# A change to a kernel

A Trainium2 kernel in raw Bass. Each change is traced through the code before it is run; then its result is given, and at the end why.

## The inputs

From the reference program:

~~~python
D_MODEL = 1024
BATCH = 1
SEQ = 512
DEPTH = 2
N_A = DEPTH // 2
N_B = DEPTH - N_A
PLE_DIM = 256
N_HEADS = 16
HEAD_DIM = 64
ROPE_DIM = 32
QK_DIM = HEAD_DIM + ROPE_DIM
Q_LORA = 384
KV_LORA = 256
MIX_WIDTH = N_HEADS * HEAD_DIM
MLA_IN = Q_LORA + KV_LORA + ROPE_DIM + MIX_WIDTH
SB_IN = 2 * MIX_WIDTH
ROPE_THETA = 10000.0
Q_BLOCK = 128
EPS = 1e-6
N_A_LAYERS = DEPTH // 2
N_B_LAYERS = DEPTH - N_A_LAYERS
CHUNK = 128
A_EXPAND = 2
A_WIDTH = A_EXPAND * D_MODEL
A_GROUPS = 16
A_GROUP_DIM = A_WIDTH // A_GROUPS
N_Q_HEADS = D_MODEL // HEAD_DIM
N_KV_HEADS = max(1, N_Q_HEADS // 8)
Q_PER_KV = N_Q_HEADS // N_KV_HEADS
B_WIDTH = N_Q_HEADS * HEAD_DIM
KV_WIDTH = N_KV_HEADS * HEAD_DIM
WINDOW = 128
EPS_2 = 1e-5
_drawn_inputs = setup_inputs
def setup_inputs(seed=0):
    out = dict(first_inputs(seed))
    for name, value in second_inputs(seed + 1).items():
        if name != "x":
            out[name + "_2"] = value
    return out
def setup_inputs(seed=0):
    import zlib
    import numpy as np
    out = dict(_drawn_inputs(seed))
    spreads = {}
    factors = {'mla_ln_g': 8.0,
     'mla_q_norm_g': 8.0,
     'mla_kv_norm_g': 8.0,
     'mla_q_head_g': 8.0,
     'mla_k_head_g': 8.0,
     'kv_ln_g': 8.0,
     'sb_ln_g': 8.0,
     'a_norm_g_2': 8.0,
     'a_ln_g_2': 31.36,
     'a_ln_b_2': 28.855,
     'a_bs_2': 8.0,
     'kv_norm_g_2': 23.258,
     'b_kv_2': 19.404,
     'b_norm_g_2': 21.512,
     'b_bq_2': 8.0,
     'b_sinks_2': 182.264,
     'final_norm_g_2': 20.359}
    for name, (base, spread) in spreads.items():
        noise = np.random.default_rng([zlib.crc32(name.encode()), seed]).standard_normal(out[name].shape)
        drawn = base * np.exp(spread * noise) if base else spread * noise
        out[name] = __import__('jax').numpy.asarray(drawn.astype(out[name].dtype))
    for name, factor in factors.items():
        out[name] = (out[name] * factor).astype(out[name].dtype)
    return out
~~~

## The kernel

This version passes the check below. Parts that the changes do not touch are left out, as marked.

~~~python
import numpy as np
from contextlib import ExitStack
import concourse.bass as bass
from concourse import mybir
F32 = mybir.dt.float32
F32R = mybir.dt.float32r
I32 = mybir.dt.int32
ALU = mybir.AluOpType
ACT = mybir.ActivationFunctionType
AX = mybir.AxisListType
P = 128
T = 512
MB = T // P
D = 1024
KD = D // P
HEADS = 16
PAIRS = HEADS // 2
HD = 64
ROPE = 32
QK = HD + ROPE
# ... lines 21 to 30 left out
KEY_COL = [0, 512, 896, 1152]
QRY_BANK = [(2, 0), (2, 128), (1, 0), (0, 0)]
QRY_COL = [0, 128, 384, 768]
TRI = 1280
PIECES = [([(1, 512, 384), (2, 896, 384)], 512, TRI), ([(0, 0, 512)], 0, 512)]
def constants():
# ... lines 37 to 56 left out
    at, cols = 0, {}
# ... lines 58 to 87 left out
def build(nc, ctx, ins, out, cols):
    sems = {}
    def S(name):
        if name not in sems:
            sems[name] = ctx.enter_context(nc.semaphore(name))
        return sems[name]
    base = 16512
    at = [base]
# ... lines 96 to 104 left out
    at[0] = (at[0] + 63) // 64 * 64
# ... lines 106 to 110 left out
    sg = keep("sg", [P, KD, T])
    tmp = [keep(f"tmp{s}", [P, T]) for s in range(2)]
    SGM = at[0]
    sgm = [keep(f"sgm{s}", [P, T]) for s in range(2)]
# ... lines 115 to 133 left out
    assert at[0] <= nc.sbuf_usable_end
    def put(name, shape, kb, dt=F32, of=None):
        off = (R2 if of is None else of) + int(kb * 1024)
        assert of is not None or off + int(np.prod(shape[1:])) * 4 <= R2 + R2_SIZE, name
        return nc.alloc_sbuf_tensor_at(name, shape, dt, offset=off)
    ps = [nc.alloc_psum_tensor(f"ps{b}", [P, T], F32) for b in range(8)]
# ... lines 140 to 142 left out
    masks = put("masks", [P, nmask], 12)
    p_tok = put("p_tok", [P, MB, PLE], 0, of=SGM)
    pTh, pTl = put("pTh", [P, 2, T], 52, F32R), put("pTl", [P, 2, T], 56, F32R)
    pe_out = [put("pe_out0", [P, KD, T], 0, of=SG), put("pe_out1", [P, KD, T], 32)]
    pTh0, pTl0 = put("pTh0", [P, 2, T], 36, F32R), put("pTl0", [P, 2, T], 40, F32R)
    cqh, cql = put("cqh", [P, 5, T], 0, F32R), put("cql", [P, 5, T], 10, F32R)
    q_tok = put("q_tok", [P, MB, HEADS * QK], 20)
    kv_tok = put("kv_tok", [P, PAIRS, MB, 4 * HD], 44)
    o_m = put("o_m", [P, PAIRS, 2 * T], 44, F32R)
# ... lines 152 to 163 stand in the diff
    head_g = put("head_g", [P, 2, QK], 76)
    rope_b = [put(f"rope_b{s}", [P, MB, ROPE], 84.5 + 0.5 * s) for s in range(2)]
    kT_sh = put("kT_sh", [P, KD, T], 32)
    v_sh = put("v_sh", [P, MB, D], 48)
    qT_sb = put("qT_sb", [P, KD, T], 64)
    k_both = [put(f"k_both{s}", [P, T], 12 + 2 * s, F32R) for s in range(2)]
    q_both = [put(f"q_both{s}", [P, T], 28 + 2 * s, F32R) for s in range(2)]
    q_low = [put("q_low", [P, T], 26, F32R), nc.alloc_sbuf_tensor_at("q_low1", [P, T], F32R, offset=SGM - 2048)]
    KQ = k_both, q_both, q_low
    k_both0 = [put(f"k_both0{s}", [P, T], 2 * s, F32R, of=SGM) for s in range(2)]
    q_both0 = [put(f"q_both0{s}", [P, T], 4 + 2 * s, F32R, of=SGM) for s in range(2)]
    q_low0 = [put("q_low0", [P, T], 8, F32R, of=SGM), q_low[1]]
    KQ0 = k_both0, q_both0, q_low0
    k_both1 = [put(f"k_both1{s}", [P, T], 25 + 2 * s, F32R, of=base) for s in range(2)]
    q_both1 = [put(f"q_both1{s}", [P, T], 32 + 32 * s, F32R) for s in range(2)]
    q_low1 = [put("q_low10", [P, T], 29, F32R, of=base), q_low[1]]
    KQ1 = k_both1, q_both1, q_low1
    def head_rows(s, other=False):
        return slice(HD * (s ^ other), HD * (s ^ other) + HD)
    v_pair2 = put("v_pair2", [P, MB, P], 10)
    sp = [put(f"sp{s}", [P, TRI], 5 * s) for s in range(2)]
    sp_h, sp_l = put("sp_h", [P, TRI], 16, F32R), put("sp_l", [P, TRI], 21, F32R)
    sp_0 = [put("sp_00", [P, TRI], 80), put("sp_01", [P, TRI], 0, of=base)]
    sp_h0 = [put(f"sp_h0{s}", [P, TRI], 5 + 10 * s, F32R, of=base) for s in range(2)]
    sp_l0 = [put(f"sp_l0{s}", [P, TRI], 10 + 10 * s, F32R, of=base) for s in range(2)]
# ... lines 189 to 229 left out
    q_ss, k_ss = little(HEADS, MB), little(HEADS, MB)
    mx, nb, ssum, rsum, esink = little(MB), little(MB), little(MB), little(MB), little(MB)
# ... lines 232 to 253 left out
    first_item, n_items = {}, 0
    for name, n in (("p0", 2), ("h_mla", 8), ("latent", 5), ("o_mla", 8), ("x0", 8), ("h_kv", 8), ("h_sb", 8), ("o_sb", 8),
                    ("p1", 2), ("x1", 8), ("h_g", 8), ("y", 16), ("h_bq", 8), ("h_bkv", 8), ("o_b", 8)):
        first_item[name] = n_items
# ... lines 258 to 299 left out
    lin, loads, n_groups = {}, [], 0
# ... lines 301 to 306 left out
        lin[L.name] = L
        L.load0, L.group0 = len(loads), n_groups
        L.read, L.read0 = read_by.get(L.name, (L.name + "_read", 0))
# ... lines 310 to 377 left out
    def _(pe):
# ... lines 379 to 382 left out
        def group(L, g, i=None, before={}):
            G = L.group0 + g
            for l, last in ((0, "o_read"), (1, "o2_read")):
                if G == lin[f"out{l}"].group0 + 1:
                    pe.wait_ge(S(last), HEADS)
# ... lines 388 to 393 left out
            if G == lin["b_out"].group0 + 1:
                pe.wait_ge(S("ow_read"), HEADS)
# ... lines 396 to 399 left out
            if G in norm_bank:
                pe.wait_ge(S("rstd_ok"), norm_bank[G])
            banks = ps[4 * (G % 2):4 * (G % 2) + 4]
            if G >= 2:
                pe.wait_ge(S(group_read[G - 2][0]), group_read[G - 2][1] + (0 if i is None else 8 * i))
# ... lines 405 to 412 left out
            for k in range(L.kt):
                r = L.load0 + g * L.lpg + k // 2
                if k % 2 == 0:
                    pe.wait_ge(S("lo_ready"), (r + 1) + (0 if i is None else 2 * L.lpg * i))
                pe.wait_ge(S("act_lo"), L.items[k] + 1)
# ... lines 418 to 449 left out
        def norm(r, G):
            bank = ps[4 * ((G + 1) % 2) + 3]
            def sums():
                pe.wait_ge(S(group_read[G - 1][0]), group_read[G - 1][1])
# ... lines 454 to 471 left out
        def x_columns(a, b):
            def do():
                if a == 0:
                    pe.wait_ge(S("gains_ok"), 2)
                    pe.wait_ge(S("act_lo"), 2)
# ... lines 477 to 512 left out
        def to_T(s, ring, sem, bank=6):
            for m in range(MB):
                t = pe.transpose(ps[bank][0:QK, m * P:(m + 1) * P], ring[s][:, m, :], ident)
            t.then_inc(S(sem), 1)
        def mla_q(h, s):
            pe.wait_ge(S("qk_ring"), 2 * h + 2)
            pe.wait_ge(S("kT_ok"), h)
            if h > 2:
                pe.wait_ge(S("o_read"), h - 2)
            to_T(s, q_ring, "qT_done")
        def mla_k(h, s):
            pe.wait_ge(S("qT_ok"), h + 1)
            to_T(s, k_ring, "kT_done")
        def mla_scores(h, s, first):
            pe.wait_ge(S("kT_ok"), h + 1)
            if not first:
                pe.wait_ge(S("exp_done"), MB * h)
            for j in reversed(range(MB)):
                b, c = QRY_BANK[j]
                n = (j + 1) * P
                pe.matmul(ps[b][:, c:c + n], qT[s][0:QK, j * P:(j + 1) * P], kT[s][0:QK, 0:n],
                          start=j != 0, stop=False, skip_group_check=True)
                pe.matmul(ps[b][:, c + j * P:c + n], ident_r[:, :], causal_r[:, :], start=False, stop=True, skip_group_check=True)\
# ... lines 536 to 543 stand in the diff
                    b, c = KEY_BANK[j]
# ... lines 545 to 560 stand in the diff
            mla_scores(h, s, first)
            if first:
                pe.wait_ge(S(group_read[G + 3][0]), group_read[G + 3][1])
            if not last:
                mla_q(h + 1, 1 - s)
            if i < PAIRS - 1:
                mla_gate_tile(lin["mla_gate1"], i, 7, 4 * s, 4 * s + 2)
            if not last:
                mla_k(h + 1, 1 - s)
# ... lines 570 to 576 stand in the diff
        def first_head():
            pe.wait_ge(S(group_read[G + 2][0]), group_read[G + 2][1])
            pe.wait_ge(S("masks_ok"), 5)
            pe.wait_ge(S("qk_ring"), 2)
            to_T(0, q_ring, "qT_done", 3)
            to_T(0, k_ring, "kT_done", 2)
        linear("kv_up", late={1: first_head})
        for h in range(HEADS):
            mla_step(h, h % 2, h // 2)
        def on_the_way(l):
            assert lin[f"out{l}"].group0 % 2 == 0
            def spatial_weights():
                pe.wait_ge(S("o2_read"), HEADS)
                pe.wait_ge(S("src_ready"), source(first_item["p1"] + 1))
                pe.wait_ge(S("ws_in"), 16)
                for g in range(GROUPS):
                    t = pe.transpose(ps[4 + g // 4][:, (g % 4) * P:(g % 4 + 1) * P], ws_tok[:, g, :], ident)
                    if g % 4 == 3:
# ... lines 595 to 602 stand in the diff
        linear("sh_v")
        linear("sb_gate")
        def sb_scores(s, kq):
            kb, qb, ql = kq[0][s], kq[1][s], kq[2][s]
            for j in reversed(range(MB)):
                b, c = KEY_BANK[j]
                n = T - j * P
                bank = ps[3 * s + b]
                kk, qq = slice(j * P, (j + 1) * P), slice(j * P, T)
                pe.matmul(bank[:, c:c + n], kb[:, kk], qb[:, qq], start=j != 2, stop=False, skip_group_check=True)
                pe.matmul(bank[:, c:c + n], kb[:, kk], ql[:, qq], start=False, stop=False, skip_group_check=True)
                t = pe.matmul(bank[:, c:c + P], ident_r[:, :], strict_r[:, :], start=False, stop=False, skip_group_check=True)
                if j < 2:
                    t.then_inc(S("z_done"), 1)
        def sb_tails(h, s, first=False):
            _, sp_h, sp_l = soft_parts(s, first)
            for j in reversed(range(MB)):
# ... lines 620 to 629 left out
        def sb_values(h, s, pair):
            pe.wait_ge(S("a_done"), h + 1)
            pe.wait_ge(S("v2_ok"), pair + 1)
# ... lines 633 to 638 left out
        def sb_step(h, s, pair, scores=True):
# ... lines 640 to 646 left out
        G = lin["sb_q"].group0
        assert G % 2 == 0
        def q_tile(j, a, b):
            L = lin["sb_q2"]
            r = L.load0 + j
            if a == 0:
                pe.wait_ge(S("lo_ready"), r + 1)
                if j < 2:
                    pe.wait_ge(S(group_read[G - 1][0]), group_read[G - 1][1])
# ... lines 656 to 694 left out
        def ws_sums():
            G = lin["g_v"].group0
            pe.wait_ge(S("ws_ok"), 4)
            pe.wait_ge(S(group_read[G][0]), group_read[G][1])
# ... lines 699 to 718 left out
        G = lin["b_q1"].group0
        assert G % 2 == 0
        def keys_and_q():
            pe.wait_ge(S(group_read[G - 1][0]), group_read[G - 1][1])
# ... lines 723 to 752 left out
        def win_values(h, s, e, first=False):
# ... lines 754 to 761 left out
        def win_q(i, bank=W_Q):
# ... lines 763 to 782 left out
        def win_step(h):
            i, s = h // 2, h % 2
            gate = i + 1 < PAIRS
# ... lines 786 to 813 left out
        pe.wait_ge(S("wexp_done"), HEADS)
        linear("b_out", before={1: lambda: win_values(HEADS - 1, 1, 1)})
        for k in range(KD):
            pe.wait_ge(S("fin_ready"), k + 1)
            if k % 4 == 0:
                G = lin["b_out"].group0 + k // 4
                pe.wait_ge(S(group_read[G][0]), group_read[G][1])
            if k == 5:
                for n, (sem, count, t) in enumerate((("acc_done", 7 * 4 + 6, acc), ("sq_done", 8 * 4 + 8, sq[1]))):
                    pe.wait_ge(S(sem), count)
                    for m in range(MB):
                        last = pe.matmul(result_bank(3, 1)[:, T - MB + m:T - MB + m + 1], t[:, m * P:(m + 1) * P], ones[:, 0:1],
                                         start=n == m == 0, stop=n == 1, skip_group_check=True)
                last.then_inc(S("norm_done"), 1)
# ... lines 828 to 832 left out
    def _(act):
        link = Chain(act, S("act_chain"))
# ... lines 835 to 839 left out
        def split(r, i=None):
# ... lines 841 to 847 left out
            act.activation(slab(w_hi[r % 2], L, nk, w), slab(stage[r % 4], L, nk, w), ACT.Copy).then_inc(S("hi_ready"), 1)
        def hi(s):
# ... lines 850 to 854 left out
            else:
                act.wait_ge(S("src_ready"), source(s))
                act.activation(h, src, ACT.Copy).then_inc(S("act_hi"), 1)
        def used(name):
            act.wait_ge(S("ring_used"), end_load(name))
        def group_done(L, g, i=None):
            act.wait_ge(S("ring_used"), L.load0 + (g + 1) * L.lpg + (0 if i is None else i * 2 * L.lpg))
        def linear(name, read=None, extra=(), first=None, further=False, near=False):
# ... lines 863 to 903 left out
        def silu_gate(L, g, n, bank):
            k = 4 * g + n
            act.wait_ge(S(L.read), k + 1)
            act.activation(sg[:, k, :], sg[:, k, :], ACT.Silu).then_inc(S("sg_ready"), 1)
        def copy_to(t):
            def read(L, g, n, bank):
                act.activation(chunk(t, 4 * g + n), bank[:, :], ACT.Copy).then_inc(S(L.read), 1)
# ... lines 911 to 929 left out
        for k in range(2):
            act.wait_ge(S("p_T"), k + 1)
            act.activation(pTh0[:, k, :], ps[4 + k][:, :], ACT.Copy).then_inc(S("act_hi"), 1)
# ... lines 933 to 944 left out
        def the_masks():
            act.wait_ge(S("masks_in"), 16)
            m0 = cols["neg_tri"][0]
            for t, name in ((neg_tri_r, "neg_tri"), (causal_r, "causal"), (strict_r, "strict_t"), (window_r, "window")):
                a, b = cols[name]
                act.activation(t[:, :], masks[:, a - m0:b - m0], ACT.Copy).then_inc(S("masks_ok"), 1)
            act.wait_ge(S("cst_in"), 16)
            act.activation(ident_r[:, :], ident, ACT.Copy).then_inc(S("masks_ok"), 1)
# ... lines 953 to 960 left out
        def latent_squares(rows):
            for m in rows:
                for (a, b), to in (((0, Q_LORA), lat_ss[:, m:m + 1]), ((Q_LORA, Q_LORA + KV_LORA), lat_ss[:, MB + m:MB + m + 1]),
                                   ((Q_LORA + KV_LORA, 672), kr_ss[:, m, :])):
                    last = act.activation(lat_sq[:, m, a:b], proj[:, m, a:b], ACT.Square, accum_out=to)
            last.then_inc(S("lat_sq"), 1)
# ... lines 967 to 974 left out
        act.activation(sgm[0][:, :], sgm[0][:, :], ACT.Silu).then_inc(S("sg_ready"), 1)
# ... lines 976 to 992 left out
        def k_squares(g):
            act.wait_ge(S("kv_up_read"), MB * (g + 1))
            step = lin["q_up"].n + g
            act.wait_ge(S("tok_red"), step)
            for a in range(2):
                t = act.activation(sq_tok[:, :, 2 * a * HD:2 * (a + 1) * HD].rearrange("p m (s d) -> p m s d", s=2),
                                   kv_tok[:, 2 * g + a, :, :].rearrange("p m (s c) -> p m s c", s=2)[:, :, :, 0:HD], ACT.Square)
            t.then_inc(S("tok_sq"), 1)
        act.wait_ge(S("kr_ok"), 1)
        linear("q_up", q_read)
        def head_T(h, s, sem, to, g, ok, bank=6):
            act.wait_ge(S(sem), h + 1)
            if not (isinstance(h, int) and h < 2):
                act.wait_ge(S("s_done"), MB * (h - 1))
            act.activation(to[s][0:QK, :], ps[bank][0:QK, :], ACT.Identity, scale=gain(g, 0, QK)).then_inc(S(ok), 1)
        def first_head():
            head_T(0, 0, "qT_done", qT, "q", "qT_ok", 3)
            head_T(0, 0, "kT_done", kT, "k", "kT_ok", 2)
        linear("kv_up", kv_read, [nothing, lambda: act.preload_act_table_set("exp_and_others"), nothing, first_head], near=True)
        def probs(h, s, first=False, between=None):
            if not first:
                act.wait_ge(S("pT_done"), h)
            for r, j in enumerate(reversed(range(MB))):
                if r == (1 if first else 2) and between:
                    between()
                act.wait_ge(S("nb_done"), MB * h + (r + 1 if j > 1 else MB))
                b, c = QRY_BANK[j]
                n = (j + 1) * P
# ... lines 1021 to 1031 stand in the diff
        def mla_tanh(j):
# ... lines 1033 to 1064 stand in the diff
            return read
        def sigmoid(l, r, after):
            def read(L, g, n, bank):
                k = 4 * g + n
                if k >= 2:
                    act.wait_ge(S("x_new"), 8 * r + k - 1)
                act.activation(sgm[k % 2][:, :], bank[:, :], ACT.Sigmoid).then_inc(S(L.read), 1)
                if k:
                    hi(first_item[after] + k - 1)
                    square(r, k - 1)
            return read
        def rest_of_layer(l, r, after):
# ... lines 1077 to 1079 left out
            linear(f"gate{l}", sigmoid(l, r, after), further=True)
# ... lines 1081 to 1091 left out
        def soft(h, s, first=False):
            z = soft_parts(s, first)[0]
            done = []
# ... lines 1095 to 1101 left out
            for p, (_, a, b) in enumerate(PIECES):
                link.wait(done[p])
                done[p] = link.mark(act.activation(z[:, a:b], z[:, a:b], ACT.Exp, scale=-1.0))
            for p, (_, a, b) in enumerate(PIECES):
                link.wait(done[p])
                act.activation(z[:, a:b], z[:, a:b], ACT.Ln, bias=1.0).then_inc(S("soft_done"), 1)
        def weights(h, s, first=False):
# ... lines 1109 to 1114 left out
        def sb_values(i, first=False):
# ... lines 1116 to 1118 left out
            act.activation(v_pair2[:, :, :], vs, ACT.Copy).then_inc(S("v2_ok"), 1)
        def q_twice(pair, s, kq):
            q = qT_sb[head_rows(s), pair, :] if isinstance(pair, int) else qT_sb[head_rows(s), bass.ds(pair, 1), :]
            act.activation(kq[1][s][head_rows(s, True), :], q, ACT.Copy).then_inc(S("q_twice"), 1)
        def sb_pair(i, first=False, second_last=False, last=False):
# ... lines 1124 to 1150 left out
        soft(0, 0, first=True)
        split_to(lin["sb_q2"].load0 + 3)
        soft(1, 1, first=True)
# ... lines 1154 to 1157 left out
        sb_pair(0, first=True)
# ... lines 1159 to 1171 left out
        def g_silu(L, g, n, bank):
            if n % 2 == 0:
                return
            for m in (n - 1, n):
                act.wait_ge(S(L.read), 4 * g + (L.read0 + m + 1))
                act.activation(sgm[m % 2][:, :], sgm[m % 2][:, :], ACT.Silu).then_inc(S("gs_ready"), 1)
            for m in (n - 1, n):
                act.wait_ge(S("src_ready"), 4 * g + (m + source(first_item["y"])))
                act.activation(chunk(yh, 4 * g + m), tmp[m % 2][:, :], ACT.Copy).then_inc(S("act_hi"), 1)
# ... lines 1181 to 1189 left out
        with act.Fori(0, GROUPS // 4) as i:
            for s in range(4):
                g = 4 * i + s
                act.wait_ge(S("sv_free"), g + 1)
                act.activation(v_ring[s][:, :, :], v_g[:, bass.ds(g, 1), :, :], ACT.Copy).then_inc(S("vr_ok"), 1)
        act.preload_act_table_set("silu_and_others")
        linear("g_g", g_silu, further=True)
        def x_square(r, after=None):
            def read(L, g, n, bank):
# ... lines 1199 to 1202 left out
                if not after:
                    act.activation(sg[:, k, :], xT[:, k, :], ACT.Identity, scale=gain("final", k)).then_inc(S("fin_ready"), 1)
# ... lines 1205 to 1208 left out
        def win_q(i, bank=W_Q):
# ... lines 1210 to 1212 left out
            act.activation(q_hi[i % 2][0][:, :], ps[bank][:, :], ACT.Copy, scale=HD ** -0.5).then_inc(S("bq_hi"), 1)
# ... lines 1214 to 1223 left out
        def win_probs_T(h, s):
# ... lines 1225 to 1229 left out
            act.activation(flat[:, T:T + 384], ps[W_PROBS + 1][:, 0:384], ACT.Copy).then_inc(S("pwT_ok"), 1)
        def gate_tanh(j):
            act.wait_ge(S("b_gate_read"), j + 1)
            if j > 1:
                act.wait_ge(S("sg_ready"), 2 * PAIRS + j - 1)
            act.activation(sgm[j % 2][:, :], sg[:, j, :], ACT.Tanh).then_inc(S("tanh_ok"), 1)
# ... lines 1236 to 1248 left out
        def keys_and_q():
            for e in range(2):
                act.wait_ge(S("k2_T"), e + 1)
                for s in range(2):
                    act.activation(k_hl[s][:, e, :], ps[W_SCORES[1] + e][:, :], ACT.Copy).then_inc(S("k2_hi"), 1)
            win_q(0, bank=W_SCORES[0] + 1)
        linear("b_q1", None, [nothing, nothing, keys_and_q, lambda: act.preload_act_table_set("exp_and_others")], near=True)
        win_q(1, bank=W_PROBS)
# ... lines 1257 to 1269 left out
    def _(dve):
        link = Chain(dve, S("dve_chain"))
# ... lines 1272 to 1276 left out
        def split(r, i=None):
# ... lines 1278 to 1280 left out
            dve.wait_ge(S("hi_ready"), r + 1 + (0 if i is None else 8 * i))
            dve.tensor_tensor(slab(w_lo[r % 2], L, nk, w), slab(stage[r % 4], L, nk, w), slab(w_hi[r % 2], L, nk, w), ALU.subtract)\
               .then_inc(S("lo_ready"), 1)
        def lo(s):
# ... lines 1285 to 1287 left out
            if name in ROUND:
                dve.scalar_tensor_tensor(l, xT[:, k, :], gain(name, k), h, ALU.mult, ALU.subtract).then_inc(S("act_lo"), 1)
            else:
                dve.tensor_tensor(l, src, h, ALU.subtract).then_inc(S("act_lo"), 1)
        def tmp_free(name, k):
            if first_item[name] + k >= 2:
                dve.wait_ge(S("act_lo"), first_item[name] + max(k - 1, 0))
        def group_done(L, g, i=None):
            dve.wait_ge(S("ring_used"), L.load0 + (g + 1) * L.lpg + (0 if i is None else i * 2 * L.lpg))
        def linear(name, read=None, extra=(), then=None, first=None, further=False, near=False):
            L, extra = lin[name], list(extra)
            def reads(g, banks, i=None):
                if read:
                    if L.load0 + (g + 1) * L.lpg < len(loads):
                        group_done(L, g, i)
                    at = g if i is None else g + 2 * i
# ... lines 1304 to 1336 left out
        def add_square(r, k):
# ... lines 1338 to 1342 left out
            dve.tensor_tensor(acc[:, :], sq[0][:, :] if k == 1 else acc[:, :], sq[k % 2][:, :], ALU.add).then_inc(S("acc_done"), 1)
        def mean_square(r, eps, sums):
            dve.wait_ge(S("norm_done"), r + 1)
            dve.tensor_scalar(nrm, sums, 1.0 / D, eps, ALU.mult, ALU.add).then_inc(S("nrm_in"), 1)
# ... lines 1347 to 1389 left out
        def extra_input(l):
            def make(k):
# ... lines 1392 to 1394 left out
                dve.tensor_copy(tmp[s % 2][:, :], ps[4 + k][:, :]).then_inc(S("src_ready"), 1)
            return make
        for k in range(2):
            dve.wait_ge(S("act_hi"), k + 1)
            dve.tensor_tensor(pTl0[:, k, :], ps[4 + k][:, :], pTh0[:, k, :], ALU.subtract).then_inc(S("act_lo"), 1)
            split_to(k)
        linear("proj0", None, [lambda: stream("h_mla", 0, 4, take_x), lambda: stream("h_mla", 4, KD, take_x)])
        def angles():
# ... lines 1403 to 1417 left out
            dve.tensor_scalar(turns, turns, float(np.pi / 2), None, ALU.add).then_inc(S("angles"), 2)
# ... lines 1419 to 1445 left out
        def latent(k):
# ... lines 1447 to 1449 left out
            dve.tensor_scalar(tmp[s % 2][:, :], ps[lat_bank(k)][:, :], gain("latent", k), None, ALU.mult).then_inc(S("src_ready"), 1)
# ... lines 1451 to 1457 left out
        dve.tensor_tensor(sgm[0][:, :], ps[3][:, :], rstd[:, :], ALU.mult).then_inc(S("mla_gate0_read"), 1)
# ... lines 1459 to 1463 left out
        def head_sums(ss, n, name, later=()):
            def read(L, g, m, bank):
                if m < MB - 1 or g in later:
                    return
                step = g + (0 if name == "q" else lin["q_up"].n) + 1
                to = ss[:, 4 * g:4 * g + 4, :]
                dve.wait_ge(S("tok_sq"), step)
                dve.tensor_reduce(to.rearrange("p h m -> p m h"), sq_tok[:, :, 0:n].rearrange("p m (h d) -> p m h d", h=4),
                                  AX.X, ALU.add).then_inc(S("tok_red"), 1)
                dve.wait_ge(S("tok_red"), step)
                if name == "q":
                    dve.tensor_scalar(to, to, 1e-6 * QK, None, ALU.add).then_inc(S("q_ss_in"), 1)
                else:
                    link(dve.tensor_tensor(to, to, kr_ss.rearrange("p m o -> p o m").to_broadcast([P, 4, MB]), ALU.add))
                    dve.tensor_scalar(to, to, 1.0 / QK, 1e-6, ALU.mult, ALU.add).then_inc(S("k_ss_in"), 1)
            return read
        linear("q_up", head_sums(q_ss, 4 * QK, "q"))
        G = lin["kv_up"].n - 1
        linear("kv_up", head_sums(k_ss, 4 * HD, "k", (G,)), near=True)
        dve.wait_ge(S("q_ss_ok"), 4)
        def maxima(h):
            def scaled(j, n):
                link.wait(n)
                scale = q_ss[:, h, j:j + 1] if isinstance(h, int) else q_ss[:, bass.ds(h, 1), j]
                dve.scalar_tensor_tensor(nb[:, j:j + 1], mx[:, j:j + 1], -1.0, scale, ALU.mult, ALU.mult).then_inc(S("nb_done"), 1)
            last = None
            for r, j in enumerate(reversed(range(MB))):
                b, c = QRY_BANK[j]
                dve.wait_ge(S("s_done"), MB * h + (r + 1 if j > 1 else MB))
                n = link.mark(dve.tensor_reduce(mx[:, j:j + 1], ps[b][:, c:c + (j + 1) * P], AX.X, ALU.max))
                if last:
                    scaled(*last)
# ... lines 1496 to 1552 stand in the diff
                k = 4 * g + n
                dve.tensor_tensor(xT[:, k, :], xT[:, k, :], bank[:, :], ALU.add).then_inc(S("src_ready"), 1)
                if 0 < k < 4:
                    lo(first_item[f"x{l}"] + k - 1)
            return read
        def add_gated(r, after):
            def read(L, g, n, bank):
                k = 4 * g + n
                dve.wait_ge(S(L.read), L.read0 + k + 1)
                dve.wait_ge(S(f"proj{r - 1}_read"), k + 1)
                link(dve.tensor_tensor(sgm[k % 2][:, :], sgm[k % 2][:, :], pe_out[r - 1][:, k, :], ALU.mult))
                dve.tensor_tensor(xT[:, k, :], xT[:, k, :], sgm[k % 2][:, :], ALU.add).then_inc(S("x_new"), 1)
# ... lines 1565 to 1568 left out
        def rest_of_layer(l, r, after, meanwhile=nothing):
# ... lines 1570 to 1574 left out
            linear(f"gate{l}", add_gated(r, after), further=True)
# ... lines 1576 to 1586 left out
        def soft(h, s, first=False):
            z, sp_h, sp_l = soft_parts(s, first)
            for p, (parts_, a, b) in enumerate(PIECES):
# ... lines 1590 to 1596 left out
                dve.tensor_tensor(sp_l[:, a:b], z[:, a:b], sp_h[:, a:b], ALU.subtract).then_inc(S("sp_done"), 1)
# ... lines 1598 to 1614 left out
        soft(0, 0, first=True)
        split_to(lin["sb_q2"].load0 + 3)
        soft(1, 1, first=True)
        q_read(2)
        q_read(3)
        dve.wait_ge(S("sg_ready"), 16)
# ... lines 1621 to 1639 left out
        def ws_bias():
            G = lin["g_v"].group0
# ... lines 1642 to 1648 left out
            dve.tensor_tensor(bs_all[:, :, :], bs_all[:, :, :], ws_b[:, :, :], ALU.add).then_inc(S("ws_bias"), 1)
        linear("g_v", v_stats, [nothing, nothing, norm(2, 1e-5, "g_v")] + [nothing] * 4 + [ws_bias])
        def v_moments():
# ... lines 1652 to 1657 left out
            dve.tensor_scalar(bn_rs, bn_mv[:, :, 1], 1e-5, None, ALU.add).then_inc(S("bn_in"), 1)
# ... lines 1659 to 1661 left out
        def two_gated(g, n):
            ks = [4 * g + n, 4 * g + n + 1]
            for s, k in enumerate(ks):
                dve.wait_ge(S("gs_ready"), k + 1)
                dve.tensor_tensor(chunk(ug, k), chunk(ug, k), sgm[s][:, :], ALU.mult).then_inc(S("sgm_free"), 1)
            for s, k in enumerate(ks):
                dve.wait_ge(S("sgm_free"), k + 3)
                dve.wait_ge(S("act_lo"), k + (first_item["y"] - 1))
                dve.tensor_tensor(tmp[s][:, :], chunk(ug, k), v_g[:, k, :, :] if isinstance(k, int) else v_g[:, bass.ds(k, 1), :, :],
                                  ALU.mult).then_inc(S("src_ready"), 1)
            for s, k in enumerate(ks):
                dve.wait_ge(S("act_hi"), k + (first_item["y"] + 1))
                dve.tensor_tensor(chunk(yl, k), tmp[s][:, :], chunk(yh, k), ALU.subtract).then_inc(S("act_lo"), 1)
# ... lines 1675 to 1686 left out
        def add_x(r, after=None):
            def read(L, g, n, bank):
# ... lines 1689 to 1691 left out
                dve.tensor_tensor(xT[:, k, :], xT[:, k, :], bank[:, :], ALU.add).then_inc(S("x_new"), 1)
# ... lines 1693 to 1701 left out
        def q_rows(L, g, n, bank):
            c = L.groups[g][0]
            dve.scalar_tensor_tensor(bq_tok[:, c // P:c // P + 4, n, :], bank[:, :].rearrange("p (i d) -> p i d", i=4), nrm[:, n:n + 1],
                                     bq_all[:, c:c + T].rearrange("p (i d) -> p i d", i=4), ALU.mult, ALU.add).then_inc(S(L.read), 1)
# ... lines 1706 to 1725 left out
        def keys_lo():
            for e in range(2):
                dve.wait_ge(S("k2_hi"), 2 * e + 2)
                for s in range(2):
                    rows = head_rows(s, True)
                    dve.tensor_tensor(k_hl[s][rows, e, :], ps[W_SCORES[1] + e][rows, :], k_hl[1 - s][rows, e, :], ALU.subtract)\
                       .then_inc(S("k2_lo"), 1)
        def win_q_lo(i, bank=W_Q):
# ... lines 1734 to 1738 left out
        def gate_read(j):
            dve.wait_ge(S("ring_used"), lin["b_gate"].load0 + j + 1)
            dve.scalar_tensor_tensor(sg[:, j, :], ps[W_Q][:, :], 0.5, rstd[:, :], ALU.mult, ALU.mult).then_inc(S("b_gate_read"), 1)
        def win_out(h):
            i = h // 2
            dve.wait_ge(S("sg_ready"), 2 * PAIRS + i + 1)
# ... lines 1745 to 1791 left out
    def _(pool):
        link = Chain(pool, S("pool_chain"))
# ... lines 1794 to 1802 left out
        for k in range(1, KD):
# ... lines 1804 to 1806 left out
            pool.tensor_tensor(acc[:, :], sq[0][:, :] if k == 1 else acc[:, :], sq[k % 2][:, :], ALU.add).then_inc(S("acc_done"), 1)
# ... lines 1808 to 1811 left out
        def rotate(to, src, w, s, add_sem):
            pool.tensor_tensor(to, src, rope[:, w, :, :], ALU.mult)
            pool.tensor_tensor(rope_b[s][:, :, 0:16], src[:, :, 16:32], rope[:, w + 1, :, 0:16], ALU.mult)
            link(pool.tensor_tensor(rope_b[s][:, :, 16:32], src[:, :, 0:16], rope[:, w + 1, :, 16:32], ALU.mult))
            pool.tensor_tensor(to, to, rope_b[s][:, :, :], ALU.add).then_inc(S(add_sem), 1)
# ... lines 1817 to 1820 left out
        def head_root(ss, name, g):
            root(ss[:, 4 * g:4 * g + 4, :].rearrange("p h m -> p (h m)"), 4 * MB, name + "_in", g + 1, name + "_ok")
        for g in range(4):
            head_root(q_ss, "q_ss", g)
        head_root(k_ss, "k_ss", 0)
        pool.wait_ge(S("kr_ok"), 1)
        pool.wait_ge(S("k_ss_ok"), 1)
        def mla_head(h, s, pair, first=False):
            if not first:
                pool.wait_ge(S("kT_done"), h - 1)
            one = isinstance(h, int)
            q = q_tok[:, :, h * QK:(h + 1) * QK] if one else q_tok[:, :, bass.ds(h * QK, QK)]
            k = (kv_tok[:, pair:pair + 1, :, :] if one else kv_tok[:, bass.ds(pair, 1), :, :])[:, :, :, 2 * HD * s:2 * HD * s + HD]
            k = k.rearrange("p o m d -> p (o m) d")
            r = k_ss[:, h, :] if one else k_ss[:, bass.ds(h, 1), :]
            r = r.rearrange("p (m o) -> p m o", o=1) if one else r.rearrange("p o m -> p m o")
            pool.tensor_copy(q_ring[s][:, :, 0:HD], q[:, :, 0:HD])
            rotate(q_ring[s][:, :, HD:QK], q[:, :, HD:QK], 0, s, "qk_ring")
# ... lines 1839 to 1861 stand in the diff
            kb, qb, ql = kq[0][s], kq[1][s], kq[2][s]
            def of_pair(t, cs=slice(0, T)):
                return t[head_rows(s), pair, cs] if isinstance(pair, int) else t[head_rows(s), bass.ds(pair, 1), cs]
            for t, h in ((kT_sh, kb), (qT_sb, qb)):
                last = pool.tensor_copy(h[head_rows(s), :], of_pair(t))
            link(last)
            for t, h, l in ((kT_sh, kb, kb[head_rows(s, True), :]), (qT_sb, qb, ql[head_rows(s), :])):
                for c in (T // 2, 0):
                    cs = slice(c, c + T // 2)
                    last = pool.tensor_tensor(l[:, cs], of_pair(t, cs), h[head_rows(s), cs], ALU.subtract)
            last.then_inc(S("kq_ok"), 1)
        pool.wait_ge(S("sh_k_read"), 8)
        def no_low(t, s):
            link(pool.memset(t[head_rows(s, True), :].bitcast(F32), 0.0))
# ... lines 1876 to 1896 left out
        pool.wait_ge(S("kq_ok"), HEADS)
        pool.wait_ge(S("q_twice"), HEADS)
        pool.dma_start(ws_tok[:, :, :], ins["a_ws_2"][0].rearrange("g t s -> t g s")).then_inc(S("ws_in"), 16)
        pool.wait_ge(S("o2_read"), HEADS)
# ... lines 1901 to 1923 left out
        def win_rotate(i):
# ... lines 1925 to 1927 left out
            pool.tensor_tensor(bqr[:, :, :], bqr[:, :, :], bq_t[:, :, :], ALU.add).then_inc(S("bq_ok"), 1)
            pool.wait_ge(S("bq_ok"), i + 1)
        def win_q_twice(i):
# ... lines 1931 to 1937 left out
            pool.tensor_copy(both[0][head_rows(1), :], both[0][head_rows(0), :]).then_inc(S("bq_dup"), 1)
            pool.wait_ge(S("bq_dup"), i + 1)
        def gate_silu(j):
            pool.wait_ge(S("tanh_ok"), j + 1)
            link(pool.tensor_scalar(sgm[j % 2][:, :], sgm[j % 2][:, :], 1.0, None, ALU.add))
            pool.tensor_tensor(sg[:, j, :], sgm[j % 2][:, :], sg[:, j, :], ALU.mult).then_inc(S("sg_ready"), 1)
        def win_o_lo(i):
            pool.wait_ge(S("act_hi"), i + (first_item["o_b"] + 1))
            pool.wait_ge(S("bq_ok"), i + 1)
            pool.tensor_tensor(o_bl[:, i, :], tmp[i % 2][:, :], o_bh[:, i, :], ALU.subtract).then_inc(S("act_lo"), 1)
            pool.wait_ge(S("act_lo"), i + (first_item["o_b"] + 1))
# ... lines 1949 to 1955 left out
        for half in range(2):
            pool.tensor_tensor(k_dup[:, :, :, half * HD:(half + 1) * HD], r, t, ALU.add).then_inc(S("k_dup"), 1)
# ... lines 1958 to 1963 left out
        for s in range(2):
            pool.tensor_copy(k_hz[s][head_rows(s), :, :], k_hl[s][head_rows(s), :, :]).then_inc(S("k2_z"), 1)
# ... lines 1966 to 2004 left out
~~~

## The check

Each version is built for the chip and then run in the instruction-level simulator with its race detector on. The run must end, and the outputs must be finite and agree with the reference within bounds. A version can fail by a data race, a semaphore race, a deadlock, NaN or inf, wrong values, a read of memory that it has not written, or a refusal by the build. The simulator fills memory that was never written with NaN and refuses most reads of bytes that still belong to an earlier tile.

## Change 1, to the kernel above

~~~diff
--- before.py
+++ after.py
@@ -152,12 +152,14 @@
     o_mh, o_ml = o_m[:, :, 0:T], o_m[:, :, T:2 * T]
     proj = put("proj", [P, MB, 672], 20)
     pr = put("pr", [P, TRI], 0)
-    prT = put("prT", [P, TRI], 5)
+    prT_h, prT_l = put("prT_h", [P, TRI], 5, F32R), put("prT_l", [P, TRI], 4, F32R, of=SGM)
     lat_sq = put("lat_sq", [P, MB, 672], 56)
     sq_tok = put("sq_tok", [P, MB, 4 * QK], 4, of=SGM)
     qT = [put(f"qT{s}", [P, T], 10 + 2 * s) for s in range(2)]
     kT = [put(f"kT{s}", [P, T], 14 + 2 * s) for s in range(2)]
-    v_pair = put("v_pair", [P, MB, P], 18)
+    q_tok_r = put("q_tok_r", [P, MB, HEADS * QK], 20, F32R)
+    v_hl = [put("v_hl0", [P, MB, P], 18, F32R), q_tok_r[:, :, 0:P]]
+    o_part = q_tok[:, :, 2 * QK:2 * QK + P]
     q_ring = [put(f"q_ring{s}", [P, MB, QK], 76 + 1.5 * s) for s in range(2)]
     k_ring = [put(f"k_ring{s}", [P, MB, QK], 79 + 1.5 * s) for s in range(2)]
     rope = put("rope", [P, 5, MB, ROPE], 82)
@@ -536,8 +538,8 @@
                     .then_inc(S("s_done"), 1)
         def mla_probs_T(h, first):
             if not first:
-                pe.wait_ge(S("pT_a"), h)
-                pe.wait_ge(S("pT_b"), h)
+                pe.wait_ge(S("pT_a"), 3 * h)
+                pe.wait_ge(S("pT_b"), 3 * h)
             for n, q in enumerate(reversed(range(MB))):
                 pe.wait_ge(S("p_ready"), MB * h + (n + 1))
                 for j in range(q + 1):
@@ -545,16 +547,18 @@
                     t = pe.transpose(ps[3 + b][:, c + (q - j) * P:c + (q - j + 1) * P],
                                      pr[:, QRY_COL[q] + j * P:QRY_COL[q] + (j + 1) * P], ident)
             t.then_inc(S("pT_done"), 1)
-        def mla_values(h, pair, first):
-            pe.wait_ge(S("pT_a"), h + 1)
-            pe.wait_ge(S("pT_b"), h + 1)
-            pe.wait_ge(S("v_ok"), pair + 1)
+        def mla_values(h, first):
+            pe.wait_ge(S("pT_a"), 3 * h + 3)
+            pe.wait_ge(S("pT_b"), 3 * h + 3)
+            pe.wait_ge(S("v_ok"), h + 1)
+            pe.wait_ge(S("v_lo"), h + 1)
             pe.wait_ge(S("kT_ok"), min(h + 3, HEADS))
             if not first:
                 pe.wait_ge(S("o_read"), h)
             for j in range(MB):
-                t = pe.matmul(ps[6][:, j * P:T], v_pair[:, j, :], prT[:, KEY_COL[j]:KEY_COL[j] + T - j * P],
-                              start=j == 0, stop=j == MB - 1, skip_group_check=True)
+                at = slice(KEY_COL[j], KEY_COL[j] + T - j * P)
+                pe.matmul(ps[6][:, j * P:T], v_hl[h % 2][:, j, :], prT_h[:, at], start=j == 0, stop=False, skip_group_check=True)
+                t = pe.matmul(ps[6][:, j * P:T], v_hl[h % 2][:, j, :], prT_l[:, at], start=False, stop=j == MB - 1, skip_group_check=True)
             t.then_inc(S("o_done"), 1)
         def mla_step(h, s, i):
             first, last = h == 0, h == HEADS - 1
@@ -570,7 +574,7 @@
             if i < PAIRS - 1:
                 mla_gate_tile(lin["mla_gate1"], i, 7, 4 * s + 2, 4 * s + 4)
             if not first:
-                mla_values(h - 1, (h - 1) // 2, h == 1)
+                mla_values(h - 1, h == 1)
             mla_probs_T(h, first)
         G = lin["kv_up"].group0
         assert G % 2 == 0
@@ -595,8 +599,9 @@
                         t.then_inc(S("ws_T"), 1)
             if l:
                 return {2: extra_inputs(1), 6: spatial_weights}
-            return {1: lambda: mla_values(HEADS - 1, PAIRS - 1, False)}
-        pe.wait_ge(S("pT_a"), HEADS)
+            return {1: lambda: mla_values(HEADS - 1, False)}
+        pe.wait_ge(S("pT_a"), 3 * HEADS)
+        pe.wait_ge(S("pT_b"), 3 * HEADS)
         linear("out0", before=on_the_way(0))
         linear("gate0")
         linear("sh_k", 1)
@@ -1021,11 +1026,12 @@
                 scale = q_ss[:, h, j:j + 1] if isinstance(h, int) else q_ss[:, bass.ds(h, 1), j]
                 act.activation(pr[:, QRY_COL[j]:QRY_COL[j] + n], ps[b][:, c:c + n], ACT.Exp, bias=nb[:, j:j + 1],
                                scale=scale, accum_out=ssum[:, j:j + 1]).then_inc(S("exp_done"), 1)
-        def probs_T(h, first=False):
+        def probs_T(h):
             act.wait_ge(S("pT_done"), h + 1)
-            if not first:
+            if h:
                 act.wait_ge(S("o_done"), h)
-            act.activation(prT[:, 0:T], ps[3][:, :], ACT.Copy).then_inc(S("pT_a"), 1)
+            for b, (c, n) in enumerate(((0, T), (T, 384), (896, 384))):
+                act.activation(prT_h[:, c:c + n], ps[3 + b][:, 0:n], ACT.Copy).then_inc(S("pT_a"), 1)
         def o_hi(pair, buf, sem, name, t=tmp[0]):
             act.wait_ge(S(sem), 2 * pair + 2)
             act.activation(chunk(buf, pair), t[:, :], ACT.Copy).then_inc(S("act_hi"), 1)
@@ -1033,32 +1039,49 @@
             act.wait_ge(S("mla_gate1_read"), j)
             act.wait_ge(S("sg_ready"), j)
             act.activation(tmp[1][:, :], sgm[j % 2][:, :], ACT.Tanh).then_inc(S("mla_tanh"), 1)
-        def mla_pair(i):
-            a, b = 2 * i, 2 * i + 1
-            first, last = i == 0, i == PAIRS - 1
-            probs(a, 0, first, lambda: head_T(b, 1, "qT_done", qT, "q", "qT_ok"))
-            head_T(b, 1, "kT_done", kT, "k", "kT_ok")
-            if not last:
+        def mla_v(h):
+            i, s = h // 2, h % 2
+            if h > 1:
+                act.wait_ge(S("o_done"), h - 1)
+            else:
+                act.wait_ge(S("qk_ring"), 4)
+            act.activation(v_hl[s][:, :, head_rows(s)], kv_tok[:, i, :, 2 * HD * s + HD:2 * HD * (s + 1)], ACT.Copy).then_inc(S("v_ok"), 1)
+        def mla_part(h):
+            act.wait_ge(S("o_done"), h + 1)
+            if h > 1:
+                act.wait_ge(S("o_gated"), h - 1)
+            else:
+                act.wait_ge(S("qk_ring"), 8)
+            s = h % 2
+            act.activation(o_part[head_rows(s), :, :], ps[6][head_rows(s, True), :].rearrange("p (m t) -> p m t", m=MB), ACT.Copy)\
+               .then_inc(S("o_part"), 1)
+        def mla_step(h):
+            i, s = h // 2, h % 2
+            more = h < HEADS - 1
+            if h:
+                probs_T(h - 1)
+            probs(h, s, h == 0, (lambda: head_T(h + 1, 1 - s, "qT_done", qT, "q", "qT_ok")) if more else None)
+            if more:
+                head_T(h + 1, 1 - s, "kT_done", kT, "k", "kT_ok")
+            if h == 0:
+                k_squares(lin["kv_up"].n - 1)
+                mla_v(0)
+            if s == 0 and i < PAIRS - 1:
                 split_to(lin["mla_gate1"].load0 + i + 1)
-            if not first:
+            if s == 0 and i:
                 mla_tanh(i)
-                act.wait_ge(S("o_done"), a)
-            act.activation(v_pair[:, :, :].rearrange("p m (s d) -> p m s d", s=2),
-                           kv_tok[:, i, :, :].rearrange("p m (s c) -> p m s c", s=2)[:, :, :, HD:2 * HD], ACT.Copy)\
-               .then_inc(S("v_ok"), 1)
-            probs_T(a, first)
-            if first:
-                k_squares(lin["kv_up"].n - 1)
-            else:
-                o_hi(i - 1, o_mh, "o_read", "o_mla")
-            probs(b, 1, between=None if last else lambda: head_T(a + 2, 0, "qT_done", qT, "q", "qT_ok"))
-            if not last:
-                head_T(a + 2, 0, "kT_done", kT, "k", "kT_ok")
-            probs_T(b)
-        for i in range(PAIRS):
-            mla_pair(i)
+            if s and i:
+                o_hi(i - 1, o_mh, "o_gated", "o_mla")
+            if h:
+                mla_part(h - 1)
+            if more:
+                mla_v(h + 1)
+        for h in range(HEADS):
+            mla_step(h)
+        probs_T(HEADS - 1)
         split_to(lin["out0"].load0 + 1)
-        o_hi(PAIRS - 1, o_mh, "o_read", "o_mla")
+        mla_part(HEADS - 1)
+        o_hi(PAIRS - 1, o_mh, "o_gated", "o_mla")
         def x_hi(l):
             def read(L, g, n, bank):
                 hi(first_item[f"x{l}"] + 4 * g + n)
@@ -1496,57 +1519,57 @@
                 last = (j, n)
             scaled(*last)
         def normalize(h):
-            for r, j in enumerate(reversed(range(MB))):
-                dve.wait_ge(S("exp_done"), MB * h + (r + 1))
-                link(dve.reciprocal(rsum[:, j:j + 1], ssum[:, j:j + 1]))
+            dve.wait_ge(S("exp_done"), MB * h + MB)
+            link(dve.reciprocal(rsum, ssum))
+            for j in reversed(range(MB)):
                 at = slice(QRY_COL[j], QRY_COL[j] + (j + 1) * P)
                 dve.tensor_scalar(pr[:, at], pr[:, at], rsum[:, j:j + 1], None, ALU.mult).then_inc(S("p_ready"), 1)
-        def probs_T(h, first=False):
-            dve.wait_ge(S("pT_done"), h + 1)
-            if not first:
+        def probs_T(h):
+            if h:
                 dve.wait_ge(S("o_done"), h)
-            dve.tensor_copy(prT[:, T:T + 384], ps[4][:, 0:384])
-            dve.tensor_copy(prT[:, T + 384:TRI], ps[5][:, 0:384]).then_inc(S("pT_b"), 1)
-        def o_gate(h, s, pair, bank, done, read, name, t=tmp[0], lag=0, gate=None):
+            for b, (c, n) in enumerate(((0, T), (T, 384), (896, 384))):
+                dve.wait_ge(S("pT_a"), 3 * h + (b + 1))
+                dve.tensor_tensor(prT_l[:, c:c + n], ps[3 + b][:, 0:n], prT_h[:, c:c + n], ALU.subtract).then_inc(S("pT_b"), 1)
+        def o_gate(h, s, pair, bank, done, read, name, t=tmp[0], lag=0):
             dve.wait_ge(S(done), h + 1)
             dve.wait_ge(S("act_lo"), pair + (first_item[name] - lag))
             rows = slice(HD * s, HD * s + HD)
-            g = gate[rows, :] if gate is not None else sg[rows, pair, :] if isinstance(pair, int) else sg[rows, bass.ds(pair, 1), :]
+            g = sg[rows, pair, :] if isinstance(pair, int) else sg[rows, bass.ds(pair, 1), :]
             dve.tensor_tensor(t[rows, :], bank[rows, :], g, ALU.mult).then_inc(S(read), 1)
         def o_lo(pair, h, l, name):
             dve.wait_ge(S("act_hi"), pair + (first_item[name] + 1))
             dve.tensor_tensor(chunk(l, pair), tmp[0][:, :], chunk(h, pair), ALU.subtract).then_inc(S("act_lo"), 1)
         def mla_gate_read(j):
             dve.wait_ge(S("ring_used"), lin["mla_gate1"].load0 + j)
+            if j > 1:
+                dve.wait_ge(S("o_gated"), 2 * j - 2)
             dve.scalar_tensor_tensor(sgm[j % 2][:, :], ps[7][:, :], 0.5, rstd[:, :], ALU.mult, ALU.mult).then_inc(S("mla_gate1_read"), 1)
-        def mla_out(h):
-            i = h // 2
-            dve.wait_ge(S("sg_ready"), i + 1)
-            o_gate(h, h % 2, i, ps[6], "o_done", "o_read", "o_mla", gate=sgm[i % 2])
-        def mla_pair(i):
-            a, b = 2 * i, 2 * i + 1
-            first, last = i == 0, i == PAIRS - 1
-            maxima(a)
-            normalize(a)
-            if not last:
+        def mla_sum(h):
+            rows = head_rows(h % 2)
+            dve.wait_ge(S("o_part"), h + 1)
+            dve.tensor_tensor(o_part[rows, :, :], ps[6][rows, :].rearrange("p (m t) -> p m t", m=MB), o_part[rows, :, :], ALU.add)\
+               .then_inc(S("o_read"), 1)
+        def mla_step(h):
+            i, s = h // 2, h % 2
+            maxima(h)
+            if h:
+                probs_T(h - 1)
+            normalize(h)
+            if h == 0:
+                head_sums(k_ss, 4 * HD, "k")(lin["kv_up"], G, MB - 1, None)
+            if s == 0 and i < PAIRS - 1:
                 split_to(lin["mla_gate1"].load0 + i + 1)
-            if not first:
-                mla_out(a - 1)
-            probs_T(a, first)
-            maxima(b)
-            if first:
-                head_sums(k_ss, 4 * HD, "k")(lin["kv_up"], G, MB - 1, None)
-            else:
+            if s and i < PAIRS - 1:
+                mla_gate_read(i + 1)
+            if s and i:
                 o_lo(i - 1, o_mh, o_ml, "o_mla")
-            normalize(b)
-            if not last:
-                mla_gate_read(i + 1)
-            mla_out(a)
-            probs_T(b)
-        for i in range(PAIRS):
-            mla_pair(i)
+            if h:
+                mla_sum(h - 1)
+        for h in range(HEADS):
+            mla_step(h)
+        probs_T(HEADS - 1)
         split_to(lin["out0"].load0 + 1)
-        mla_out(HEADS - 1)
+        mla_sum(HEADS - 1)
         o_lo(PAIRS - 1, o_mh, o_ml, "o_mla")
         def add_out(l):
             def read(L, g, n, bank):
@@ -1839,23 +1862,45 @@
             pool.tensor_tensor(k_ring[s][:, :, 0:HD], k, r.to_broadcast([P, MB, HD]), ALU.mult)
             pool.tensor_tensor(k_ring[s][:, :, HD:QK], rope[:, 4, :, :], r.to_broadcast([P, MB, ROPE]), ALU.mult)\
                 .then_inc(S("qk_ring"), 1)
-        for s in range(2):
-            mla_head(s, s, 0, first=True)
-        head_root(k_ss, "k_ss", 1)
-        for s in range(2):
-            mla_head(2 + s, s, 1)
-        for g in range(2, 4):
-            head_root(k_ss, "k_ss", g)
-        pool.wait_ge(S("k_ss_ok"), 4)
         def mla_silu(j):
             pool.wait_ge(S("mla_tanh"), j)
             link(pool.tensor_scalar(tmp[1][:, :], tmp[1][:, :], 1.0, None, ALU.add))
             pool.tensor_tensor(sgm[j % 2][:, :], tmp[1][:, :], sgm[j % 2][:, :], ALU.mult).then_inc(S("sg_ready"), 1)
-        for i in range(2, PAIRS):
-            mla_head(2 * i, 0, i)
-            mla_silu(i - 1)
-            mla_head(2 * i + 1, 1, i)
-        mla_silu(PAIRS - 1)
+            pool.wait_ge(S("sg_ready"), j + 1)
+        def v_low(h):
+            i, s = h // 2, h % 2
+            pool.wait_ge(S("v_ok"), h + 1)
+            pool.tensor_tensor(v_hl[s][:, :, head_rows(s, True)], kv_tok[:, i, :, 2 * HD * s + HD:2 * HD * (s + 1)],
+                               v_hl[s][:, :, head_rows(s)], ALU.subtract).then_inc(S("v_lo"), 1)
+            pool.wait_ge(S("v_lo"), h + 1)
+        def mla_gated(h):
+            i, s = h // 2, h % 2
+            pool.wait_ge(S("o_read"), h + 1)
+            pool.wait_ge(S("sg_ready"), i + 1)
+            pool.wait_ge(S("act_lo"), i + first_item["o_mla"])
+            pool.tensor_tensor(tmp[0][head_rows(s), :].rearrange("p (m t) -> p m t", m=MB), o_part[head_rows(s), :, :],
+                               sgm[i % 2][head_rows(s), :].rearrange("p (m t) -> p m t", m=MB), ALU.mult).then_inc(S("o_gated"), 1)
+            pool.wait_ge(S("o_gated"), h + 1)
+        for s in range(2):
+            mla_head(s, s, 0, first=True)
+        head_root(k_ss, "k_ss", 1)
+        mla_head(2, 0, 1)
+        v_low(0)
+        mla_head(3, 1, 1)
+        for g in range(2, 4):
+            head_root(k_ss, "k_ss", g)
+        pool.wait_ge(S("k_ss_ok"), 4)
+        pool.wait_ge(S("qk_ring"), 8)
+        for h in range(1, HEADS + 2):
+            if h > 1:
+                mla_gated(h - 2)
+            if h < HEADS:
+                v_low(h)
+            if h % 2 == 0 and 0 < h < HEADS:
+                mla_silu(h // 2)
+            if h + 3 < HEADS:
+                mla_head(h + 3, (h + 3) % 2, (h + 3) // 2)
+                pool.wait_ge(S("qk_ring"), 2 * h + 8)
         root(nrm, MB, "nrm_in", 2, "nrm_ok")
         pool.wait_ge(S("x_new"), 16)
         def kq_parts(pair, s, kq):
~~~

### Trace

1. Hunks in order.
- Allocation: `prT` splits into `prT_h` (R2+5..10 KB) and `prT_l` (SGM+4..9 KB). `v_pair` becomes `v_hl[0]` (18..20 KB) and `v_hl[1]`, columns 0:128 of `q_tok`. `o_part` is `q_tok` columns 192:320.
- PE: three pT_a/pT_b counts a head, per-head `v_ok`, new `v_lo`, two F32R matmuls per j into ps[6], and tail waits of 3*HEADS.
- ACT: `mla_pair` becomes `mla_step`, with `mla_v` and `mla_part`; `o_hi` now waits on `o_gated`.
- DVE: one reciprocal, subtractions into `prT_l`, and `mla_sum`; `mla_gate_read` gains a wait.
- Pool: `v_low`, `mla_gated` and a per-head loop.

2. Does `prT_l` destroy live data? `sq_tok` occupies SGM+4..10 KB. Its last writer is `k_squares(3)` in ACT step 0, and its last reader is `head_sums` in DVE step 0, which then executes `dve.wait_ge(S("tok_red"), step)`. `prT_l` is first written in DVE step 1, so this overlap is ordered. Some later users of this space are in left-out lines. ACT reaches them after `o_done` 16 in `mla_part(15)`, when the last reader `mla_values(15)` has finished.

3. `q_tok` rows are 1536 elements and a head takes 96. `v_hl[1]` covers head 0 and part of head 1. `mla_v(1)` waits `qk_ring` 4, and each head adds 2, so both heads are copied out. `o_part` covers head 2 (192..287) and the start of head 3 (288..383). Parts 0 and 1 wait `qk_ring` 8, so heads 0..3 have been read. Heads 4 and up start at column 384. A per-core Pool lag does not break this, because the later instruction's completion needs every core, each working in order.

4. What do the matmuls compute? For s=0, columns 0:64 of v_hl are high and 64:128 are low. Output rows 0..63 are then high and 64..127 low. For s=1 these swap. `mla_part` takes `head_rows(s, True)`, the low product, into `o_part[head_rows(s)]`, and `mla_sum` adds ps[6] at `head_rows(s)`. With probabilities as `prT_h + prT_l`, all four products are present. j=0 starts over all 512 columns; every later matmul accumulates and the last stops. Values are right.

5. Operands: DVE subtracts one PSUM tensor and one SBUF tensor, both with n columns. Pool touches only SBUF. ACT moves 64 partitions across halves, as the printed `q_twice` also does. The views are [64,4,128] on both sides in `mla_sum` and `mla_gated`, and [128,4,64] in `mla_v` and `v_low`. Both halves of v_hl are written as F32R before PE passes `v_ok` and `v_lo`. `reciprocal(rsum, ssum)` takes four columns; `little` is defined in a left-out line, though `nrm` is passed bare in the same way.

6. PSUM banks 3..5: ACT copies bank 3+b and increments pT_a. DVE waits `3 * h + (b + 1)` before reading that bank, while ACT may be on another bank. The Trainium skill's PSUM page makes even read against read in one bank an error, so this wait matters, and it holds. PE rewrites these banks only at pT_a and pT_b of 3h. Before out0 uses bank 3, both reach 48.

7. Bank 6: `mla_sum(h)` waits `o_part` h+1, so ACT has finished before DVE reads. PE's `mla_q(h+1)` waits `o_read` h-1, which covers both readers of head h-2. `mla_values(h-1)` waits `kT_ok` h+2, so the transpose of head h+1 has been read out. At h=15, min gives 16, which step 14 supplied.

8. Reuse of v_hl: `mla_v(h)` waits `o_done` h-1, so values(h-2) is finished. At h=2 that is 1. `v_low(h)` follows `v_ok` h+1. `prT_h` and `prT_l` for h are written after `o_done` h, hence after values(h-1). `o_part` rows of head h wait `o_gated` h-1, meaning gated(h-2), the same parity.

9. Start-up deadlock? Pool runs heads 0, 1, root 1, head 2 (kT_done 1 from `first_head`), then `v_low(0)` waiting on `mla_v(0)`. ACT step 0 needs kT_done 2, whose PE transpose needs qk_ring 4, already posted. `k_squares(3)` needs tok_red for g=2, given in `kv_up`. Then v_ok 1 arrives, and head 3 needs kT_done 2. Root 3 needs DVE step 0's sum, which waits only on ACT's squares. Qk_ring 8 releases `mla_part(0)` in ACT step 1. No cycle.

10. Middle trip, h=7 (i=3). DVE's `mla_gate_read(4)` waits o_gated 6, meaning gated(5), in Pool iteration 7. Iteration 6 before it needs tanh(3), from ACT step 6, and v_ok 7, from ACT step 5. Its head 9 needs kT_done 8, from PE step 6. Gated(5) needs o_read 6, posted at the end of DVE step 6; sg_ready 3 from silu(2); and act_lo base+2 from `o_lo(1)` in DVE step 5. Nothing comes from DVE step 7. ACT's `o_hi(2)` also waits o_gated 6, and `o_lo(2)` follows it before `mla_sum(6)`. Gated(6), in iteration 8, can then see act_lo base+3. The chain progresses.

11. Sgm slots: gate_read(4) overwrites sgm[0], whose pair-2 readers are gated(4) and gated(5). The o_gated count of 6 is exact. For j=1 the slot has no earlier gated reader. Tanh's tmp[1] is released by sg_ready j, after silu(j-1).

12. `o_mh` overlays `kv_tok`, 4 KB a pair in both. `o_hi(i-1)` waits o_gated 2i. On Pool, gated(2i-1) sits in iteration 2i+1, after `v_low(2i-1)`, whose own wait has passed. ACT's value copies are covered by the same wait, since `v_low` waits `v_ok`. Tmp[0] is rewritten only after act_lo says `o_lo(i-1)` is finished.

13. Removed waits: the per-column exp_done waits collapse to 4h+4. The next maxima overwrites nb after that wait. ssum is rewritten by exps that wait on nb_done from after the linked reciprocal. pr is rewritten after pT_done.

14. End: Pool's range(1, 18) reaches gated(15) at h=17; silu stops at j=7 and `v_low` at 15. PE's values(15) needs pT_b 48, v_ok 16 and v_lo 16, all posted before out0's later tiles are needed. `split_to(load0 + i + 1)` stays after the kT copy. Later sigmoid writes of sgm come after ACT's wait for o_gated 16.

15. No printed line gives a fault. The riskiest access is `o_part` inside `q_tok`, shared by three engines; it is closed by `act.wait_ge(S("qk_ring"), 8)` and then by `o_gated`. The remaining doubt is left-out users of SGM+4..9 KB and of the new semaphore names. The forecast is a pass.

Verdict before the run: it passes the check (chance of passing: 82 in 100).

### Result

The version passed the check. It also gave the right result on a Trainium2 chip.

## Why change 1 passed

A near version failed with a data race:

~~~text
RaceCondition: Single-core race (core 0)
WRITE(sgm0_63) without proper synchronization with prior op READ(sgm0_63) which is Pool instruction #66, but this WRITE is only synchronized with Pool instructions through #65.
Prior Instruction I-12263 :  PL TensorTensor wait:S[act_lo]>=15 out=[dt.float32@tmp0_61_set:[[512, 64], [1, 512]]] in=[dt.float32@q_tok_96_set+192:[[6144, 64], [1536, 4], [1, 128]], dt.float32@sgm0_63_set:[[512, 64], [1, 512]]] op=AluOpType.mult  update:S[o_gated]++1
[cut]
~~~

From that version to this one:

~~~diff
--- before.py
+++ after.py
@@ -1542,4 +1542,6 @@
         def mla_gate_read(j):
             dve.wait_ge(S("ring_used"), lin["mla_gate1"].load0 + j)
+            if j > 1:
+                dve.wait_ge(S("o_gated"), 2 * j - 2)
             dve.scalar_tensor_tensor(sgm[j % 2][:, :], ps[7][:, :], 0.5, rstd[:, :], ALU.mult, ALU.mult).then_inc(S("mla_gate1_read"), 1)
         def mla_sum(h):
~~~

The easiest place to break was the reuse of `sgm`. `mla_gate_read(j)` on DVE writes `sgm[j % 2]`, and the gate is now read by `mla_gated` on Pool. DVE's waits on its own instructions no longer cover its reader.

The message names the buffer, `sgm0`, and the Pool read; the writing instruction is cut off. The Pool read waits `act_lo` >= 15, and `first_item["o_mla"]` is 2 + 8 + 5 = 15, so the pair is 0. Its output starts at partition row 0, so it is `mla_gated(0)`. The printed j > 1 call that rewrites `sgm[0]` soonest is `mla_gate_read(2)` in DVE step 3. The only difference between the versions is a wait directly before that write, and it ends the race, so this is the write. DVE had synchronized with Pool only through #65, one short of this read.

The added `dve.wait_ge(S("o_gated"), 2 * j - 2)` asks for 2 at j=2, hence heads 0 and 1, both readers of pair 0. At j=4 it asks for 6, hence heads 4 and 5. At j=1 no `mla_gated` has read `sgm[1]`.

The wait closes no cycle: gated(2j-3) needs `o_read` 2j-2, posted at the end of DVE step 2j-2, while the wait stands in step 2j-1.

The deciding rule comes from the message and the code: a write on one engine needs a semaphore wait covering the last read on another. The architecture page says the same of unsynchronized engines.

The trace in hindsight. The forecast was right. Steps 10 and 11 decided it: step 10 showed that the `o_gated` wait can be met in a middle trip, and step 11 that a count of 6 at j=4 covers both readers of the old gate.

Step 15 ranked `o_part` as the riskiest access, while the near version broke at `sgm`, a place step 11 had already closed.

Steps 2 and 15 left users of SGM+4..9 KB in unprinted lines, and step 5 rested on the unprinted `little`. The pass settles these for the simulator, and the reported chip run gave the right result.

To carry over. When a read of a reused buffer moves from the engine that also rewrites it to another engine, check that the rewrite waits for the last new reader of that slot, and that this wait needs nothing issued later on the waiting engine.
